# A change to a kernel

A Trainium2 kernel in raw Bass. Each change is traced through the code before it is run; then its result is given, and at the end why.

## The inputs

From the reference program:

~~~python
D_MODEL = 1024
BATCH = 1
SEQ = 256
DEPTH = 1
M_HEADS = 4
M_DQK = 128
M_DV = 128
M_CHUNK = 64
CONV_W = 4
F_HEADS = 8
F_DH = 64
Q_BLOCK = 128
N_EXPERTS = 32
TOP_K = 4
D_FF = D_MODEL
SWIGLU_ALPHA = 1.702
SWIGLU_LIMIT = 7.0
MOE_BLOCK = 256
DN_ALPHA = (2.0 * DEPTH) ** 0.25
DN_BETA = (8.0 * DEPTH) ** -0.25
LN_EPS = 1e-5
M_W = M_HEADS * M_DV
F_W = F_HEADS * F_DH
MQK_W = 2 * M_HEADS * M_DQK
MQK_OFF = 0
MV_OFF = MQK_OFF + MQK_W
MO_OFF = MV_OFF + M_W
MI_OFF = MO_OFF + M_W
MF_OFF = MI_OFF + M_HEADS
FQ_OFF = MF_OFF + M_HEADS
FK_OFF = FQ_OFF + F_W
FV_OFF = FK_OFF + F_W
FF_OFF = FV_OFF + F_W
GM_OFF = FF_OFF + F_HEADS
GF_OFF = GM_OFF + D_MODEL
IN_COLS = GF_OFF + D_MODEL
SPLIT_IDX = (MV_OFF, MO_OFF, MI_OFF, MF_OFF, FQ_OFF, FK_OFF, FV_OFF, FF_OFF, GM_OFF, GF_OFF)
kernel_name = "hybrid_mlstm_fox_moe_deepnorm"
_drawn_inputs = setup_inputs
def setup_inputs(seed: int = 0) -> dict:
    key = jax.random.key(seed)
    ks = jax.random.split(key, 20)
    L, D, E, F = DEPTH, D_MODEL, N_EXPERTS, D_FF
    def nrm(k, shape, scale):
        return jax.random.normal(k, shape, jnp.float32) * scale
    col_scale = np.ones((IN_COLS,), np.float32)
    col_scale[MV_OFF:MV_OFF + M_W] = DN_BETA
    col_scale[FV_OFF:FV_OFF + F_W] = DN_BETA
    b_off = np.zeros((IN_COLS,), np.float32)
    b_off[MF_OFF:MF_OFF + M_HEADS] = np.linspace(3.0, 6.0, M_HEADS)
    b_off[FF_OFF:FF_OFF + F_HEADS] = np.linspace(1.0, 5.0, F_HEADS)
    x = nrm(ks[0], (BATCH, SEQ, D), 1.0)
    w_in = nrm(ks[1], (L, D, IN_COLS), D ** -0.5) * jnp.asarray(col_scale)
    b_in = nrm(ks[2], (L, IN_COLS), 0.02) + jnp.asarray(b_off)
    m_conv_w = nrm(ks[3], (L, CONV_W, MQK_W), CONV_W ** -0.5)
    m_conv_b = nrm(ks[4], (L, MQK_W), 0.02)
    m_norm_g = 1.0 + nrm(ks[5], (L, M_W), 0.02)
    w_bm = nrm(ks[6], (L, M_W, D), DN_BETA * M_W ** -0.5)
    w_bf = nrm(ks[7], (L, F_W, D), DN_BETA * F_W ** -0.5)
    w_o = nrm(ks[8], (L, D, D), DN_BETA * D ** -0.5)
    ln1_g = 1.0 + nrm(ks[9], (L, D), 0.02)
    ln1_b = nrm(ks[10], (L, D), 0.02)
    w_router = nrm(ks[11], (L, D, E), D ** -0.5)
    b_router = nrm(ks[12], (L, E), 0.01)
    w_gu = nrm(ks[13], (L, E, D, 2 * F), DN_BETA * D ** -0.5)
    b_gu = nrm(ks[14], (L, E, 2 * F), 0.02)
    w_dn = nrm(ks[15], (L, E, F, D), DN_BETA * F ** -0.5)
    b_dn = nrm(ks[16], (L, E, D), 0.02)
    ln2_g = 1.0 + nrm(ks[17], (L, D), 0.02)
    ln2_b = nrm(ks[18], (L, D), 0.02)
    return {"x": x, "w_in": w_in, "b_in": b_in, "m_conv_w": m_conv_w, "m_conv_b": m_conv_b,
            "m_norm_g": m_norm_g, "w_bm": w_bm, "w_bf": w_bf, "w_o": w_o,
            "ln1_g": ln1_g, "ln1_b": ln1_b, "w_router": w_router, "b_router": b_router,
            "w_gu": w_gu, "b_gu": b_gu, "w_dn": w_dn, "b_dn": b_dn,
            "ln2_g": ln2_g, "ln2_b": ln2_b}
def setup_inputs(seed=0):
    import zlib
    import numpy as np
    out = dict(_drawn_inputs(seed))
    spreads = {}
    factors = {'m_conv_b': 8.0,
     'm_norm_g': 31.057,
     'b_router': 6.943,
     'b_gu': 8.0,
     'b_dn': 6.31,
     'ln2_g': 23.808,
     'ln2_b': 24.01,
     'w_bf': 3.361}
    for name, (base, spread) in spreads.items():
        noise = np.random.default_rng([zlib.crc32(name.encode()), seed]).standard_normal(out[name].shape)
        drawn = base * np.exp(spread * noise) if base else spread * noise
        out[name] = __import__('jax').numpy.asarray(drawn.astype(out[name].dtype))
    for name, factor in factors.items():
        out[name] = (out[name] * factor).astype(out[name].dtype)
    return out
~~~

## The kernel

This version passes the check below. Parts that the changes do not touch are left out, as marked.

~~~python
from contextlib import ExitStack
import concourse.bass as bass
from concourse import mybir
F32 = mybir.dt.float32
BF16 = mybir.dt.bfloat16
F32R = mybir.dt.float32r
I32 = mybir.dt.int32
U32 = mybir.dt.uint32
ALU = mybir.AluOpType
ACT = mybir.ActivationFunctionType
AX = mybir.AxisListType
P = 128
D = 1024
T = 256
TT = T // P
KC = D // P
M_HEADS, M_D = 4, 128
F_HEADS, F_D = 8, 64
CONV_W = 4
E = 32
TOP_K = 4
D_FF = 1024
SLOTS = 64
MAX_ITEMS = T * TOP_K // SLOTS + E - 1
ITEMS = MAX_ITEMS + 1
GATHER_FIRST = 7
ALPHA = 2.0 ** 0.25
LN_EPS = 1e-5
SW_ALPHA, SW_LIMIT = 1.702, 7.0
NEG = -1e30
MQK, MV, MO, MI, MF, FQ, FK, FV, FF, GM, GF = 0, 1024, 1536, 2048, 2052, 2056, 2568, 3080, 3592, 3600, 4624
GROUPS = [MQK, MQK + 512, MV, FQ, FK, FV, MO, GM, GM + 512, GF, GF + 512]
TOKEN_MAJOR = {2, 5}
W_B0, W_B1, W_O0, W_O1, WO_MID = 11, 12, 13, 14, 15
RAW_REGIONS = 3
REGIONS = 6
RWORDS = KC * 512
ARENA = 9372
SLOT_WORDS = 2 * D_FF
SLOTS_E = 12
HALF = SLOTS_E // 2
THIRD = HALF * SLOT_WORDS
GU_SLOTS = KC
SPLITS = 4
TAIL = ["Y0", "Y1", "Y2", "O0", "Y3", "O1", "Y4", "O2", "Y5", "O3", "Y6", "Y7", "O4", "O5", "O6", "O7"]
TAIL_AT = 4 * len(GROUPS)
N_SPLIT = TAIL_AT + len(TAIL)
BLOCK_UNIT, BLOCK_BANK = [], []
# ... lines 49 to 55 left out
def tail_unit(name):
    return TAIL_AT + TAIL.index(name)
def last_unit(n):
    return 4 * n + 3 if n < 11 else tail_unit({W_B0: "Y3", W_B1: "Y7", W_O0: "O3", W_O1: "O7"}[n])
UNITS = [(1, [2 * u, 2 * u + 1]) for u in range(4)] + [(0, [0, 1, 2, 3]), (0, [4, 5, 6, 7])]
STEPS = [
# ... lines 62 to 64 left out
V_STEPS = [
# ... lines 66 to 68 left out
PARAM_ROWS = dict(mqk=0, mo=8, fq=12, fk=16, gm=20, gf=28, cw=36, cb=68, ng=76)
N_PARAM = 80
def build(nc, x, w_in, b_in, m_conv_w, m_conv_b, m_norm_g, w_bm, w_bf, w_o, ln1_g, ln1_b,
          w_router, b_router, w_gu, b_gu, w_dn, b_dn, ln2_g, ln2_b, out):
    with ExitStack() as ctx:
        def sb(name, shape, dt=F32):
            return ctx.enter_context(nc.sbuf_tensor(name, shape, dt))
        def sem(name):
            return ctx.enter_context(nc.semaphore(name))
        bank = [ctx.enter_context(nc.psum_tensor(f"bank{b}", [P, 512], F32)) for b in range(8)]
        with ExitStack() as early:
            early.enter_context(nc.sbuf_tensor("below_split", [P, 2 * THIRD], F32))
            split = early.enter_context(nc.sbuf_tensor("split", [P, THIRD], F32R))
        with ExitStack() as early:
            early.enter_context(nc.sbuf_tensor("below_heads", [P, THIRD - 4096], F32))
            heads_split = early.enter_context(nc.sbuf_tensor("heads_split", [P, 4096], F32R))
        ring = sb("ring", [P, 3 * THIRD])
        first = ring[:, 0:THIRD]
        arena = sb("arena", [P, ARENA])
        place, at = [first], [0]
        def parts(words, n, t):
            w = n * t
            return [words[:, k * w:(k + 1) * w].rearrange("p (b t) -> p b t", t=t) for k in range(2)]
        x_hi, x_lo = parts(split[:, 0:2 * KC * T], KC, T)
        y_hi, y_lo = x_hi, x_lo
        w_split = [split[:, 2 * KC * T + 2 * KC * P * k:2 * KC * T + 2 * KC * P * (k + 1)] for k in range(SPLITS)]
        wo_mid = sb("wo_mid", [P, 2 * D])
        hm_hi, hm_lo = parts(heads_split[:, 0:2048], 4, T)
        hf_hi, hf_lo = parts(heads_split[:, 2048:4096], 4, T)
        def region(n):
            o = THIRD + (n % RAW_REGIONS) * RWORDS
            return ring[:, o:o + RWORDS]
        def raw_pieces(k):
# ... lines 102 to 113 left out
        def split_pieces(k, part):
            w = w_split[k % SPLITS][:, part * KC * P:(part + 1) * KC * P]
            if k < TAIL_AT and k // 4 in TOKEN_MAJOR:
                return [w.rearrange("p (c n) -> p c n", n=512)]
            if k < TAIL_AT or TAIL[k - TAIL_AT][0] == "Y":
                return [w.rearrange("p (c n) -> p c n", n=P)]
            return [w]
        def slot(half, k):
            o = half % 3 * THIRD + k % HALF * SLOT_WORDS
            return ring[:, o:o + SLOT_WORDS]
        h = sb("h", [P, TT, D])
# ... lines 125 to 137 left out
        def take(words):
            at[0] += words
            return place[0][:, at[0] - words:at[0]]
        pt_words = take(6 * 512)
        PT = pt_words.rearrange("p (u n) -> p u n", n=512)
# ... lines 143 to 159 left out
        hfT = fqT
        assert at[0] == 4 * SLOT_WORDS
        qk = take(2048).rearrange("p (b t) -> p b t", t=T)
        fkz = take(2048).rearrange("p (b t) -> p b t", t=T)
        assert at[0] == THIRD
        place[0], at[0] = arena, 0
        ln_g, ln_b = wo_mid[:, 0:D], wo_mid[:, D:2 * D]
        moe_at = at[0]
        gm = take(2048).rearrange("p (b t) -> p b t", t=T)
        gf = take(2048).rearrange("p (b t) -> p b t", t=T)
        mo = take(1024).rearrange("p (b t) -> p b t", t=T)
        hmT = mo
        hT = gf
        moe_end, route_at = at[0], at[0]
        vm = take(TT * M_HEADS * (M_D + 1)).rearrange("p (a h d) -> p a h d", a=TT, h=M_HEADS)
        fv = take(TT * 512).rearrange("p (a n) -> p a n", a=TT)
# ... lines 176 to 178 left out
        row_mid = take(T).bitcast(BF16)
        route_end = at[0]
        rowpack = take(T)
        upad = take(2 * (T + 4)).rearrange("p (b t) -> p b t", b=2)
# ... lines 183 to 185 left out
        rrec = small[:, 64:96]
        msum = small[:, 96:128]
        hstat = small[:, 128:128 + 16]
        hrstd = small[:, 144:152]
        rden = small[:, 152:160]
        bn6 = small[:, 160:160 + 24]
        lstat = small[:, 184:184 + 4]
        lrstd = small[:, 188:190]
        colT = take(TT * 64).rearrange("p (a r) -> p a r", a=TT)
        em = take(8).rearrange("p (a h) -> p a h", a=TT)
        assert at[0] <= ARENA, at[0]
        at[0] = moe_at
        xgT = take(512).rearrange("p (c s) -> p c s", s=SLOTS)
        glu, sig, lin, half_act, act = (take(512) for _ in range(5))
        actT = take(512).rearrange("p (c s) -> p c s", s=P)
        ydn = take(512)
        pick = take(TT * SLOTS).rearrange("p (a s) -> p a s", a=TT)
        gated = take(TT * P).rearrange("p (a s) -> p a s", a=TT)
        gatedT = take(TT * P).rearrange("p (a t) -> p a t", a=TT)
        selb_w = take(SLOTS // 2)
        assert at[0] <= moe_end
        selb = selb_w.bitcast(BF16)[0:96, :]
        at[0] = route_at
        lg = take(TT * E).rearrange("p (a e) -> p a e", a=TT)
        br = take(E)
        top8 = take(TT * 8).rearrange("p (a k) -> p a k", a=TT)
        idx8 = take(TT * 8).rearrange("p (a k) -> p a k", a=TT)
        idxf = take(TT * 8).rearrange("p (a k) -> p a k", a=TT)
        ntop = take(2)
        gsum = take(2)
        mask = take(TT * E).rearrange("p (a e) -> p a e", a=TT)
        gexp = take(TT * E).rearrange("p (a e) -> p a e", a=TT)
        gpg = take(TT * 64).rearrange("p (a r) -> p a r", a=TT)
        gpgT = take(T).rearrange("p (a t) -> p a t", a=TT)[0:64]
        iota_e = take(E)
        iota_slot = take(SLOTS)
        iota_item = take(ITEMS)
        item_off = take(ITEMS)
        cnt = take(1)
        nb = take(1)
        st_col = take(1)
        start_sb = take(E)
        ownT = take(ITEMS)
        own = take(ITEMS)
        local = take(TT * ITEMS).rearrange("p (a i) -> p a i", a=TT)
        igate = take(TT * ITEMS).rearrange("p (a i) -> p a i", a=TT)
        slot1 = take(TT * E).rearrange("p (a e) -> p a e", a=TT)
        assert at[0] <= route_end, (at[0], route_end)
        mask3 = sb("mask3", [P, TT, 3, E], BF16)
        nbb = sb("nbb", [96, 1], BF16)
        nbB = sb("nbB", [32, P], BF16)
        table = upad.rearrange("p b t -> p (b t)")[0:1, :].bitcast(I32)
        items_end = table[:, 0:E + 1]
        last_item = table[:, E + 1:2 * E + 1]
        x_in = sem("x_in"); wg_in = sem("wg_in"); par_in = sem("par_in"); gb_in = sem("gb_in")
        bias_in = sem("bias_in"); vb_in = sem("vb_in"); wr_in = sem("wr_in"); br_in = sem("br_in")
        ln1_in = sem("ln1_in"); ln2_in = sem("ln2_in")
        blk_in = [sem(f"blk_in{n}") for n in range(16)]
        half_in = [sem(f"half_in{b}") for b in range(2)]
        hi_sb = sem("hi_sb"); lo_sb = sem("lo_sb"); unit_used = sem("unit_used")
        slot_in = [sem(f"slot_in{k}") for k in range(SLOTS_E)]
        out_done = sem("out_done")
        consts = sem("consts"); pool_chain = sem("pool_chain"); wg_zero = sem("wg_zero")
# ... lines 249 to 256 left out
        x_hi_sb = sem("x_hi_sb"); x_lo_sb = sem("x_lo_sb"); xT_a = sem("xT_a"); hf_hi_sb = sem("hf_hi_sb")
        hf_lo_sb = sem("hf_lo_sb"); hm_hi_sb = sem("hm_hi_sb"); hm_lo_sb = sem("hm_lo_sb"); par_sb = sem("par_sb"); u_sb = sem("u_sb"); qk_sb = sem("qk_sb")
        proj_sb = sem("proj_sb"); logexp = sem("logexp"); z_sb = sem("z_sb"); rows_sb = sem("rows_sb")
        col_sb = sem("col_sb"); em_sb = sem("em_sb"); row3_sb = sem("row3_sb"); conv_sb = sem("conv_sb"); tap_sb = sem("tap_sb"); csig = sem("csig")
        max_sb = sem("max_sb"); exp_sb = sem("exp_sb"); prob_sb = sem("prob_sb"); PT_sb = sem("PT_sb")
        hf_sb = sem("hf_sb"); dec_sb = sem("dec_sb"); ptm_sb = sem("ptm_sb"); num_sb = sem("num_sb")
        hvar = sem("hvar"); heads_stat = sem("heads_stat"); hstd = sem("hstd"); hn_sb = sem("hn_sb"); gates_sig = sem("gates_sig"); hm_sb = sem("hm_sb")
        y_sb = sem("y_sb"); y_sum = sem("y_sum"); y_hi_sb = sem("y_hi_sb"); var1 = sem("var1"); std1 = sem("std1"); h1_sb = sem("h1_sb")
        hT_a = sem("hT_a"); lgmax = sem("lgmax"); gexp_sb = sem("gexp_sb")
        mask_sb = sem("mask_sb"); nb_sb = sem("nb_sb"); gpg_sb = sem("gpg_sb"); gpgT_sb = sem("gpgT_sb"); own_sb = sem("own_sb")
        tables = sem("tables")
        v_chain = sem("v_chain"); a_chain = sem("a_chain")
        pick_sb = sem("pick_sb"); gated_sb = sem("gated_sb"); selb_sb = sem("selb_sb")
        glu_sb = sem("glu_sb"); sig_sb = sem("sig_sb"); act_sb = sem("act_sb"); moe_v = sem("moe_v")
        xg_sb = sem("xg_sb"); actT_sb = sem("actT_sb"); gatedT_sb = sem("gatedT_sb"); ydn_sb = sem("ydn_sb")
        var2 = sem("var2"); std2 = sem("std2"); fin_sb = sem("fin_sb")
        def chunks(w):
            return w.rearrange("(c p) n -> p c n", p=P)
        def rows(v):
            return v.rearrange("(r p) -> r p", p=P)
        win = w_in[0]
        bin_ = b_in[0]
        block = ctx.enter_context(nc.Block())
        @block.sync
        def _(sp):
            for tt in range(TT):
                sp.dma_start(h[:, tt, :], x[0, tt * P:(tt + 1) * P, :]).then_inc(x_in, 16)
            def load_block(n):
                if n == WO_MID:
                    sp.dma_start(wo_mid[:, :].rearrange("p (c n) -> p c n", n=D), chunks(w_o[0][512:768, :])).then_inc(blk_in[n], 16)
                elif n == W_O1:
# ... lines 288 to 325 left out
            def load_when_split(n):
                sp.wait_ge(lo_sb, last_unit(n - RAW_REGIONS) + 1)
                load_block(n)
# ... lines 329 to 333 left out
            sp.dma_start(br, b_router[0:1, :].to_broadcast([P, E])).then_inc(br_in, 16)
            def load_slot(k, e, half):
                dst = slot(half, k)
                if k < GU_SLOTS:
                    src = w_gu[0, e, k * P:(k + 1) * P, :] if isinstance(e, int) else \
                        w_gu[0][bass.ds(e, 1), k * P:(k + 1) * P, :].rearrange("a p n -> p (a n)")
                    sp.dma_start(dst, src).then_inc(slot_in[k], 16)
                else:
                    f0 = (k - GU_SLOTS) * 2 * P
                    src = chunks(w_dn[0, e, f0:f0 + 2 * P, :]) if isinstance(e, int) else \
                        w_dn[0][bass.ds(e, 1), f0:f0 + 2 * P, :].rearrange("a (c p) n -> p (a c) n", p=P)
                    sp.dma_start(dst.rearrange("p (c n) -> p c n", n=D), src).then_inc(slot_in[k], 16)
# ... lines 346 to 371 left out
            sp.wait_ge(tables, 1)
            def load_half(e, loaded, first, half, e_last):
                last = sp.value_load(last_item[0:1, bass.ds(e_last, 1)], min_val=0, max_val=MAX_ITEMS - 1)
                for k in range(first, first + HALF):
                    sp.wait_ge(slot_in[k], loaded)
                for k in range(first, first + HALF):
                    sp.wait_ge(released, last * SLOTS_E + ((k + HALF) % SLOTS_E + 1))
                    load_slot(k, e, half)
# ... lines 380 to 394 left out
            def link(ins):
                count[0] += 1
                ins.then_inc(pool_chain, 1)
                pool.wait_ge(pool_chain, count[0])
# ... lines 399 to 455 left out
        def _(pe):
            def transposes(src, banks, done, idn=ident):
                for g in range(4):
                    for c in range(2):
                        for tt in range(TT):
                            last = pe.transpose(bank[banks[g]][:, (c * TT + tt) * P:(c * TT + tt + 1) * P],
                                                src[:, tt, (2 * g + c) * P:(2 * g + c + 1) * P], idn[:, :])
                    last.then_inc(done, 1)
            def keep_busy(n, b):
                for _ in range(n):
                    pe.matmul(bank[b][:, 0:P], identb[:, :], ones_b[:, :], start=True, stop=True)
# ... lines 467 to 469 left out
            def product(out, stationary, moving, start, stop):
                (s_hi, s_lo), (m_hi, m_lo) = stationary, moving
                pe.matmul(out, s_hi, m_hi, start=start, stop=False)
                pe.matmul(out, s_hi, m_lo, start=False, stop=False)
                return pe.matmul(out, s_lo, m_hi, start=False, stop=stop)
# ... lines 475 to 536 left out
            def turn(u):
                pe.wait_ge(prob_sb, u + 1)
                if u >= 2:
                    pe.wait_ge(PT_sb, u - 1)
                for j in range(4):
                    last = pe.transpose(bank[4 + u % 2][:, j * P:(j + 1) * P], pr[:, u % 2, j * P:(j + 1) * P], ident[:, :])
                last.then_inc(T_ps, 1)
# ... lines 544 to 557 left out
            def decay(hd):
# ... lines 559 to 568 left out
                pe.matmul(bank[3][:, 0:T], qk[:, 4 + hd, 0:P], qk[:, hd, :], start=True, stop=True)
                pe.matmul(bank[3][:, T:T + P], qk[:, 4 + hd, P:T], qk[:, hd, P:T], start=True, stop=True).then_inc(B_ps, 1)
            def numerators(hd):
                pe.wait_ge(ptm_sb, hd + 1)
                if hd < 2:
                    pe.wait_ge(PT_sb, 5 + hd)
                if hd >= 2:
                    pe.wait_ge(num_sb, hd - 1)
                o = bank[4 + hd % 2]
                w = ptm[:, hd % 2, :]
                pe.matmul(o[:, 0:M_D + 1], w[:, 0:P], vm[:, 0, hd, :], start=True, stop=True)
                pe.matmul(o[:, T:T + M_D + 1], w[:, P:T], vm[:, 0, hd, :], start=True, stop=False)
                pe.matmul(o[:, T:T + M_D + 1], w[:, T:T + P], vm[:, 1, hd, :], start=False, stop=True).then_inc(N_ps, 1)
            kinds = {"S": scores, "T": turn, "V": values, "B": decay, "N": numerators}
            for k, steps in enumerate(STEPS):
# ... lines 584 to 609 left out
            def mix(c, tt, j):
                w = [split_pieces(tail_unit(f"O{c}"), part)[0][:, j * 512:(j + 1) * 512] for part in range(2)]
                return product(bank[2 * tt + j][:, :], [y[:, c, tt * P:(tt + 1) * P] for y in (y_hi, y_lo)], w,
                               c == 0, c == KC - 1)
            def mix_both(c):
                if c == 0:
                    pe.wait_ge(proj_sb, 32)
                    pe.wait_ge(hm_sb, 2)
                pe.wait_ge(lo_sb, tail_unit(f"O{c}") + 1)
                pe.wait_ge(y_sb, c + 1)
                for tt in range(TT):
                    for j in range(2):
                        last = mix(c, tt, j)
                last.then_inc(unit_used, 1)
# ... lines 624 to 654 left out
            def open_sums(tt):
                for j in range(2):
                    pe.matmul(bank[4 + 2 * tt + j][:, :], aident[:, :], h[:, tt, j * 512:(j + 1) * 512],
                              start=True, stop=False, skip_group_check=True)
            open_sums(0)
            keep_busy(10, 2)
            for tt in range(TT):
                pe.wait_ge(mask_sb, tt + 1)
                pe.matmul(bank[3][0:96, 0:1], mask3[:, tt, :, :].rearrange("p g e -> p (g e)"), ones_b[:, 0:1],
                          start=(tt == 0), stop=(tt == TT - 1)).then_inc(cnt_ps, 1)
            pe.matmul(bank[2][:, 0:E], below[:, :], mask3[:, 0, 0, :], start=True, stop=True)
            pe.matmul(bank[2][:, E:2 * E], ones_b[:, :], mask3[:, 0, 0, :], start=True, stop=False)
            pe.matmul(bank[2][:, E:2 * E], below[:, :], mask3[:, 1, 0, :], start=False, stop=True).then_inc(cnt_ps, 1)
            open_sums(1)
            keep_busy(6, 0)
            pe.wait_ge(nb_sb, 1)
            pe.matmul(bank[1][0:96, 1:2], upto3[:, :, :].rearrange("p g e -> p (g e)"), nbb[0:32, :], start=True, stop=True)
            pe.matmul(bank[3][0:1, 0:E], nbb[0:32, :], upto3[:, 0, :], start=True, stop=True)
            pe.matmul(bank[0][:, 0:E], nbB[:, :], start64[:, :], start=True, stop=True).then_inc(end_ps, 1)
            keep_busy(6, 2)
            pe.wait_ge(gpg_sb, 1)
# ... lines 676 to 681 left out
            for tt in range(TT):
                pe.matmul(bank[1][:, tt * ITEMS:(tt + 1) * ITEMS], gpgT[0:32, tt, :], own[0:32, :], start=True, stop=True)
                last = pe.matmul(bank[2][:, tt * ITEMS:(tt + 1) * ITEMS], gpgT[32:64, tt, :], own[32:64, :],
                                 start=True, stop=True)
            last.then_inc(item_ps, 1)
            def gather(chunks=range(KC)):
                for c in chunks:
                    for tt in range(TT):
                        last = pe.matmul(bank[3][:, c * SLOTS:(c + 1) * SLOTS], h[:, tt, c * P:(c + 1) * P],
                                         pick[:, tt, :], start=(tt == 0), stop=(tt == TT - 1))
                if chunks[-1] == KC - 1:
                    last.then_inc(xg_ps, 1)
            def scatter(tile_done=None):
                for tt in range(TT):
                    for j in range(2):
                        last = pe.matmul(bank[4 + 2 * tt + j][:, :], gatedT[64 * j:64 * j + 64, tt, :],
                                         ydn[64 * j:64 * j + 64, :], start=False, stop=False, skip_group_check=True)
                    if tile_done is not None:
                        last.then_inc(tile_done, 1)
            pe.wait_ge(tables, 1)
            n = pe.value_load(items_end[0:1, E:E + 1], min_val=E, max_val=MAX_ITEMS)
            keep_busy(20, 3)
            pe.wait_ge(pick_sb, 1)
            gather()
            pe.wait_ge(xg_ps, 1)
            keep_busy(12, 0)
            def expert(e, third):
                begin, end = (pe.value_load(items_end[0:1, bass.ds(e + k, 1)], min_val=k, max_val=MAX_ITEMS) for k in range(2))
                with pe.Fori(begin, end) as i:
                    pe.wait_ge(xg_sb, i + 1)
                    pe.wait_ge(actT_sb, i + 1)
                    pe.wait_ge(gatedT_sb, i + 1)
                    for k in range(GU_SLOTS):
                        if k == GU_SLOTS // 2:
                            pe.wait_ge(ydn_sb, i + 1)
                            scatter()
                        pe.wait_ge(slot_in[k], e * 16 + 16)
                        for b in range(2):
                            for j in range(2):
                                o = D_FF * b + 512 * j
                                last = pe.matmul(bank[b][64 * j:64 * j + 64, :], xgT[:, k, :], slot(2 * third + k // HALF, k)[:, o:o + 512],
                                                 start=(k == 0), stop=(k == GU_SLOTS - 1))
                        last.then_inc(released, 1)
                        if k == GU_SLOTS - 2:
                            pe.wait_ge(selb_sb, i + 1)
                            for b in range(2):
                                for j in range(2):
                                    o = D_FF * b + 512 * j
                                    pe.matmul(bank[b][64 * j:64 * j + 64, :], selb, bias3[:, o:o + 512],
                                              start=False, stop=False)
                    pe.wait_ge(pick_sb, i + 2)
                    gather(range(GATHER_FIRST))
                    pe.wait_ge(act_sb, i + 1)
                    for q in range(4):
                        last = pe.transpose(bank[0][:, q * P:(q + 1) * P], act[:, q * P:(q + 1) * P], ident[:, :])
                    last.then_inc(tr_ps, 1)
                    gather(range(GATHER_FIRST, KC))
                    pe.wait_ge(gated_sb, i + 1)
                    for tt in range(TT):
                        last = pe.transpose(bank[1][:, tt * P:(tt + 1) * P], gated[:, tt, :], ident[:, :])
                    last.then_inc(gates_ps, 1)
                    for j in range(2):
                        o = 2 * D + 512 * j
                        pe.matmul(bank[2][64 * j:64 * j + 64, :], selb, bias3[:, o:o + 512], start=True, stop=False)
                    pe.wait_ge(actT_sb, i + 2)
                    for k in range(GU_SLOTS, SLOTS_E):
                        pe.wait_ge(slot_in[k], e * 16 + 16)
                        for c in range(2):
                            f = 2 * (k - GU_SLOTS) + c
                            for j in range(2):
                                last = pe.matmul(bank[2][64 * j:64 * j + 64, :],
                                                 actT[:, f % 4, 64 * (f // 4):64 * (f // 4) + 64],
                                                 slot(2 * third + k // HALF, k)[:, c * D + 512 * j:c * D + 512 * j + 512],
                                                 start=False, stop=(f == KC - 1))
                        last.then_inc(released, 1)
            with pe.Fori(0, E // 3) as t:
                for step in range(3):
                    expert(t * 3 + step, step)
            for e in range(E - E % 3, E):
                expert(e, e % 3)
            pe.wait_ge(ydn_sb, n + 1)
            scatter(final_ps)
        @block.scalar
        def _(sc):
            count = [0]
            def link(ins):
                count[0] += 1
                ins.then_inc(a_chain, 1)
                sc.wait_ge(a_chain, count[0])
            def split_high(k):
                n, pieces = raw_pieces(k)
                if n == 0:
                    sc.wait_ge(half_in[k // 2], 16)
                elif k == TAIL_AT or raw_pieces(k - 1)[0] != n:
                    sc.wait_ge(blk_in[n], 32 if n in (W_B0, W_B1) else 16)
                if k >= SPLITS:
                    sc.wait_ge(unit_used, k - SPLITS + 1)
                for src, dst in zip(pieces, split_pieces(k, 0)):
                    last = sc.copy(dst, src)
                last.then_inc(hi_sb, 1)
            for g in range(4):
                sc.wait_ge(xT_ps, g + 1)
                sc.copy(x_hi[:, 2 * g:2 * g + 2, :], bank[4 + g][:, :].rearrange("p (c t) -> p c t", t=T)).then_inc(x_hi_sb, 1)
                if g % 2:
                    split_high(g // 2)
            for g in range(4):
                sc.wait_ge(x_lo_sb, g + 1)
                sc.copy(hT[:, 2 * g:2 * g + 2, :], bank[4 + g][:, :].rearrange("p (c t) -> p c t", t=T)).then_inc(xT_a, 1)
            for k in range(2, SPLITS):
                split_high(k)
            def conv_sigmoid(b):
                sc.wait_ge(conv_sb, b + 1)
                if b >= 2:
                    sc.wait_ge(qk_sb, b - 1)
                sc.activation(sg_c[:, b % 2, :], cv[:, b % 2, :], ACT.Sigmoid).then_inc(csig, 1)
# ... lines 797 to 824 left out
            def softmax_exp(u):
                tt, heads = UNITS[u]
                n = (tt + 1) * P
                sc.wait_ge(max_sb, u + 1)
                if u >= 2:
                    sc.wait_ge(T_ps, u - 1)
                for j in range(len(heads)):
                    last = sc.activation(pr[:, u % 2, j * n:(j + 1) * n], bank[2 + u % 2][:, j * n:(j + 1) * n], ACT.Exp,
                                         bias=negmax[:, 4 * u + j:4 * u + j + 1],
                                         accum_out=rsum[:, 4 * u + j:4 * u + j + 1])
                last.then_inc(exp_sb, 1)
            def decay_exp(hd):
                sc.wait_ge(B_ps, hd + 1)
                if hd >= 2:
                    sc.wait_ge(ptm_sb, hd - 1)
                for s, (o, n) in enumerate(((0, T), (T, P))):
                    sc.activation(dec[:, hd % 2, o:o + n], bank[2][:, o:o + n], ACT.Exp,
                                  bias=colT[:, s, hd:hd + 1]).then_inc(dec_sb, 1)
            def open_gate(g, blocks):
                sc.wait_ge(proj_sb, blocks)
                sc.activation(g, g, ACT.Sigmoid).then_inc(gates_sig, 1)
            for k, steps in enumerate(STEPS):
# ... lines 847 to 854 left out
                if k == 17:
                    for b in range(2):
                        sc.wait_ge(hm_sb, b + 1)
                        sc.copy(hm_hi[:, 2 * b:2 * b + 2, :], hmT[:, 2 * b:2 * b + 2, :]).then_inc(hm_hi_sb, 1)
                split_high(24 + k + SPLITS)
                if k == 13:
                    sc.wait_ge(hf_sb, 4)
                    sc.copy(hf_hi, hfT).then_inc(hf_hi_sb, 1)
                    open_gate(mo, 16)
                if k == 14:
# ... lines 865 to 870 left out
            for t, name in enumerate(TAIL):
                if t + SPLITS < len(TAIL):
                    split_high(TAIL_AT + t + SPLITS)
                if name[0] == "Y":
                    f = int(name[1])
                    sc.wait_ge(y_sum, f + 1)
                    sc.copy(y_hi[:, f, :], gm[:, f, :]).then_inc(y_hi_sb, 1)
            def first_std(tt):
                sc.wait_ge(var1, tt + 1)
                sc.activation(lrstd[:, tt:tt + 1], lrstd[:, tt:tt + 1], ACT.Sqrt).then_inc(std1, 1)
            first_std(0)
            for tt in range(TT):
                for g in range(2):
                    sc.wait_ge(hT_ps, 2 * tt + g + 1)
                    sc.copy(hT[:, 4 * g:4 * g + 4, tt * P:(tt + 1) * P],
                            bank[4 + 2 * tt + g][:, :].rearrange("p (c t) -> p c t", t=P)).then_inc(hT_a, 1)
                if tt == 0:
                    first_std(1)
            for tt in range(TT):
                sc.wait_ge(lgmax, tt + 1)
                sc.activation(gexp[:, tt, :], lg[:, tt, :], ACT.Exp, bias=ntop[:, tt:tt + 1]).then_inc(gexp_sb, 1)
            sc.wait_ge(tables, 1)
            n = sc.value_load(items_end[0:1, E:E + 1], min_val=E, max_val=MAX_ITEMS)
            def take_tokens():
                sc.copy(xgT, bank[3][:, :].rearrange("p (c s) -> p c s", s=SLOTS)).then_inc(xg_sb, 1)
            sc.wait_ge(xg_ps, 1)
            take_tokens()
            with sc.Fori(0, n) as i:
                sc.wait_ge(glu_sb, i + 1)
                sc.activation(sig, glu, ACT.Sigmoid, scale=SW_ALPHA).then_inc(sig_sb, 1)
                sc.wait_ge(xg_ps, i + 2)
                take_tokens()
                sc.wait_ge(gates_ps, i + 1)
                sc.copy(gatedT, bank[1][:, 0:T].rearrange("p (a t) -> p a t", a=TT)).then_inc(gatedT_sb, 1)
                sc.wait_ge(released, i * SLOTS_E + SLOTS_E)
                sc.copy(ydn, bank[2][:, :]).then_inc(ydn_sb, 1)
            for tt in range(TT):
                sc.wait_ge(var2, tt + 1)
                sc.activation(lrstd[:, tt:tt + 1], lrstd[:, tt:tt + 1], ACT.Sqrt).then_inc(std2, 1)
        @block.vector
        def _(v):
            count = [0]
            def link(ins):
                count[0] += 1
                ins.then_inc(v_chain, 1)
                v.wait_ge(v_chain, count[0])
            def split_low(k):
                v.wait_ge(hi_sb, k + 1)
                for src, hi, lo in zip(raw_pieces(k)[1], split_pieces(k, 0), split_pieces(k, 1)):
                    last = v.tensor_tensor(lo, src, hi.bitcast(F32), ALU.subtract)
                last.then_inc(lo_sb, 1)
            for g in range(4):
                v.wait_ge(x_hi_sb, g + 1)
                v.tensor_tensor(x_lo[:, 2 * g:2 * g + 2, :], bank[4 + g][:, :].rearrange("p (c t) -> p c t", t=T),
                                x_hi[:, 2 * g:2 * g + 2, :].bitcast(F32), ALU.subtract).then_inc(x_lo_sb, 1)
                if g % 2:
                    split_low(g // 2)
# ... lines 928 to 933 left out
            def gate_inputs():
                v.wait_ge(gate_ps, 1)
                v.wait_ge(gb_in, 48)
                link(v.tensor_scalar(z, bank[2][0:64, 0:T], gbias[0:64, :], None, ALU.add))
                v.scalar_tensor_tensor(out=ln1p, in0=z, scalar=-1.0, in1=z, op0=ALU.mult, op1=ALU.min).then_inc(z_sb, 1)
                v.tensor_scalar(gate_in[0:4, :], bank[2][64:68, 0:T], gbias[64:68, :], None, ALU.add)
            def gate_rows(step):
                if step == 0:
                    v.wait_ge(logexp, 1)
                    link(v.scalar_tensor_tensor(out=logf, in0=z, scalar=0.0, in1=ln1p, op0=ALU.min, op1=ALU.subtract))
                    v.wait_ge(consts, 2)
                    link(v.tensor_tensor_scan(z, ones256, logf, 0.0, ALU.mult, ALU.add))
                else:
                    link(v.tensor_tensor(rowpack[0:4, :], gate_in[0:4, :], z[0:4, :], ALU.subtract))
                    link(v.tensor_tensor_scan(ln1p[0:4, :], rowpack[0:4, :], rowpack[0:4, :], 0.0, ALU.max, ALU.max))
                    v.tensor_scalar(rowM[0:4, :], ln1p[0:4, :], -1.0, None, ALU.mult)
                    v.scalar_tensor_tensor(out=rowpack[32:36, :], in0=z[0:4, :], scalar=-1.0, in1=ln1p[0:4, :],
                                           op0=ALU.mult, op1=ALU.subtract)
                    v.tensor_scalar(rowF[0:8, :], z[32:40, :], -1.0, None, ALU.mult).then_inc(rows_sb, 1)
            def row_parts(step):
                if step == 0:
                    v.wait_ge(rows_sb, 1)
                    link(v.tensor_copy(row3[0:8, :], rows_MF[0:8, :]))
                    link(v.tensor_tensor(rows_MF[0:8, :], rows_MF[0:8, :], row3[0:8, :], ALU.subtract))
                    link(v.tensor_copy(row_mid[0:8, :], rows_MF[0:8, :]))
                else:
                    v.tensor_copy(row3[32:40, :], row_mid[0:8, :])
                    link(v.tensor_tensor(rows_MF[0:8, :], rows_MF[0:8, :], row_mid[0:8, :], ALU.subtract))
                    v.tensor_copy(row3[64:72, :], rows_MF[0:8, :]).then_inc(row3_sb, 1)
            def conv(b):
                v.wait_ge(tap_sb, b + 1)
                cw = PARAM_ROWS["cw"]
                u, o = upad[:, b % 2, :], cv[:, b % 2, :]
                for j in range(1, CONV_W):
                    w = param[:, cw + 8 * j + b:cw + 8 * j + b + 1]
                    last = v.scalar_tensor_tensor(out=o, in0=u[:, j:j + T], scalar=w, in1=o, op0=ALU.mult, op1=ALU.add)
                    if j < CONV_W - 1:
                        link(last)
                last.then_inc(conv_sb, 1)
            def silu(b):
                v.wait_ge(csig, b + 1)
                v.scalar_tensor_tensor(out=qk[:, b, :], in0=cv[:, b % 2, :], scalar=1.0 if b < 4 else M_D ** -0.5,
                                       in1=sg_c[:, b % 2, :], op0=ALU.mult, op1=ALU.mult).then_inc(qk_sb, 1)
# ... lines 977 to 982 left out
            for k in range(8, 24):
# ... lines 984 to 993 left out
                elif 16 <= k < 20:
                    for j in range(2):
                        r = slice(64 * j, 64 * j + 64)
                        last = v.tensor_scalar(fkz[r, 2 * b + j, :], bank[b % 2][r, 0:T], param[r, 16 + b:17 + b], None, ALU.add)
                    last.then_inc(proj_sb, 1)
# ... lines 999 to 1011 left out
            def row_max(u):
                tt, heads = UNITS[u]
                k = len(heads)
                v.wait_ge(S_ps, u + 1)
                link(v.tensor_reduce(negmax[:, 4 * u:4 * u + k],
                                     bank[2 + u % 2][:, :].rearrange("p (k n) -> p k n", k=k), AX.X, ALU.max))
                v.tensor_scalar(negmax[:, 4 * u:4 * u + k], negmax[:, 4 * u:4 * u + k], -1.0, None, ALU.mult).then_inc(max_sb, 1)
            def normalise(u):
                tt, heads = UNITS[u]
                k = len(heads)
                v.wait_ge(exp_sb, u + 1)
                r = rrec[:, 4 * u:4 * u + k]
                link(v.reciprocal(r, rsum[:, 4 * u:4 * u + k]))
                pp = pr[:, u % 2, :].rearrange("p (k n) -> p k n", k=k)
                v.tensor_tensor(pp, pp, r.unsqueeze(2).to_broadcast([P, k, 512 // k]), ALU.mult).then_inc(prob_sb, 1)
            def take_turned(u):
                v.wait_ge(T_ps, u + 1)
                if u == 0:
                    v.wait_ge(bias3_done, 1)
                v.tensor_copy(PT[:, u, :], bank[4 + u % 2][:, :]).then_inc(PT_sb, 1)
            def take_values(pair):
                v.wait_ge(V_ps, pair + 1)
                v.tensor_copy(hfT[:, pair, :], bank[6 + pair % 2][:, 0:T]).then_inc(hf_sb, 1)
            def weigh(hd):
                v.wait_ge(dec_sb, 2 * hd + 2)
                if hd >= 2:
                    v.wait_ge(N_ps, hd - 1)
                v.tensor_tensor(ptm[:, hd % 2, :], bank[3][:, 0:384], dec[:, hd % 2, :], ALU.mult).then_inc(ptm_sb, 1)
# ... lines 1040 to 1063 left out
            for k, steps in enumerate(V_STEPS):
# ... lines 1065 to 1079 left out
                if k == 18:
                    for b in range(2):
                        v.wait_ge(hm_hi_sb, b + 1)
                        v.tensor_tensor(hm_lo[:, 2 * b:2 * b + 2, :], hmT[:, 2 * b:2 * b + 2, :],
                                        hm_hi[:, 2 * b:2 * b + 2, :].bitcast(F32), ALU.subtract).then_inc(hm_lo_sb, 1)
                v.wait_ge(unit_used, 24 + k + 1)
                v.tensor_scalar(dest[k], bank[k % 2][:, 0:T], param[:, pcol[k]:pcol[k] + 1], None, ALU.add).then_inc(proj_sb, 1)
# ... lines 1087 to 1089 left out
                if k == 13:
                    v.wait_ge(hstd, 1)
                    link(v.reciprocal(hrstd, hrstd))
                    for tt in range(TT):
                        for hd in range(M_HEADS):
                            j = tt * M_HEADS + hd
                            last = v.tensor_scalar(hml[:, tt, hd, :], hml[:, tt, hd, :], hstat[:, 2 * j:2 * j + 1],
                                                   hrstd[:, j:j + 1], ALU.subtract, ALU.mult)
                    last.then_inc(hn_sb, 1)
                if k == 15:
                    v.wait_ge(hf_hi_sb, 1)
                    v.tensor_tensor(hf_lo, hfT, hf_hi.bitcast(F32), ALU.subtract).then_inc(hf_lo_sb, 1)
            def merge(f):
                v.wait_ge(unit_used, tail_unit(f"Y{f}") + 1)
                v.wait_ge(gates_sig, 5 if f >= 4 else 4)
                v.tensor_tensor(gm[:, f, :], bank[4 + f % 2][:, 0:T], gm[:, f, :], ALU.mult)
                link(v.tensor_tensor(gf[:, f, :], bank[6 + f % 2][:, 0:T], gf[:, f, :], ALU.mult))
                v.tensor_tensor(gm[:, f, :], gm[:, f, :], gf[:, f, :], ALU.add).then_inc(y_sum, 1)
            def merge_low(f):
                v.wait_ge(y_hi_sb, f + 1)
                v.tensor_tensor(y_lo[:, f, :], gm[:, f, :], y_hi[:, f, :].bitcast(F32), ALU.subtract).then_inc(y_sb, 1)
            for t, name in enumerate(TAIL):
                if name[0] == "Y":
# ... lines 1113 to 1117 left out
            for tt in range(TT):
# ... lines 1119 to 1128 left out
                link(v.scalar_tensor_tensor(out=h[:, tt, :], in0=h[:, tt, :], scalar=lstat[:, 2 * tt:2 * tt + 1], in1=ln_g,
                                            op0=ALU.subtract, op1=ALU.mult))
                v.wait_ge(std1, tt + 1)
                link(v.reciprocal(lrstd[:, tt:tt + 1], lrstd[:, tt:tt + 1]))
                for j in range(2):
                    cols = slice(j * 512, (j + 1) * 512)
                    v.scalar_tensor_tensor(out=h[:, tt, cols], in0=h[:, tt, cols], scalar=lrstd[:, tt:tt + 1],
                                           in1=ln_b[:, cols], op0=ALU.mult, op1=ALU.add).then_inc(h1_sb, 1)
# ... lines 1137 to 1168 left out
            link(v.tensor_copy(cnt[0:96, :], bank[1][0:96, 1:2]))
            link(v.tensor_tensor(st_col[0:96, :], cnt[0:96, :], nb[0:96, :], ALU.subtract))
            link(v.tensor_scalar(ownT[0:96, :], iota_item[0:96, :], cnt[0:96, :], None, ALU.is_lt))
            v.scalar_tensor_tensor(out=own[0:96, :], in0=iota_item[0:96, :], scalar=st_col[0:96, :],
# ... lines 1173 to 1179 left out
            link(v.tensor_tensor(local, bank[1][:, 0:TT * ITEMS].rearrange("p (a i) -> p a i", a=TT),
                                 item_off.unsqueeze(1).to_broadcast([P, TT, ITEMS]), ALU.subtract))
            def pick_tokens(i):
                for tt in range(TT):
                    last = v.tensor_scalar(pick[:, tt, :], iota_slot, local[:, tt, bass.ds(i, 1)], None, ALU.is_equal)
                last.then_inc(pick_sb, 1)
            def gate_tokens(i):
                for tt in range(TT):
                    for j in range(2):
                        last = v.tensor_scalar(gated[:, tt, 64 * j:64 * j + 64], iota_slot, local[:, tt, bass.ds(i, 1)],
                                               igate[:, tt, bass.ds(i, 1)], ALU.is_equal, ALU.mult)
                last.then_inc(gated_sb, 1)
            def select_bias(i):
                v.tensor_scalar(selb, ones_b[0:96, 0:SLOTS], own[0:96, bass.ds(i, 1)], None, ALU.mult).then_inc(selb_sb, 1)
            v.wait_ge(own_sb, 1)
            v.wait_ge(tables, 1)
            n = v.value_load(items_end[0:1, E:E + 1], min_val=E, max_val=MAX_ITEMS)
            pick_tokens(0)
            link(v.tensor_copy(igate, bank[2][:, 0:TT * ITEMS].rearrange("p (a i) -> p a i", a=TT)))
            gate_tokens(0)
            select_bias(0)
            v.memset(ydn, 0.0).then_inc(ydn_sb, 1)
            v.memset(gatedT, 0.0).then_inc(gatedT_sb, 1)
            v.memset(actT, 0.0).then_inc(actT_sb, 1)
            with v.Fori(0, n) as i:
                v.wait_ge(xg_ps, i + 1)
                pick_tokens(i + 1)
                v.wait_ge(released, i * SLOTS_E + GU_SLOTS)
                v.tensor_scalar(glu, bank[0][:, :], SW_LIMIT, None, ALU.min).then_inc(glu_sb, 1)
                v.tensor_scalar(lin, bank[1][:, :], SW_LIMIT, -SW_LIMIT, ALU.min, ALU.max).then_inc(moe_v, 1)
                v.wait_ge(moe_v, i * 2 + 1)
                v.scalar_tensor_tensor(out=half_act, in0=lin, scalar=1.0, in1=glu, op0=ALU.add, op1=ALU.mult).then_inc(moe_v, 1)
                v.wait_ge(moe_v, i * 2 + 2)
                v.wait_ge(sig_sb, i + 1)
                v.tensor_tensor(act, half_act, sig, ALU.mult).then_inc(act_sb, 1)
                v.wait_ge(tr_ps, i + 1)
                v.tensor_copy(actT, bank[0][:, :].rearrange("p (c s) -> p c s", s=P)).then_inc(actT_sb, 1)
                v.wait_ge(gates_ps, i + 1)
                gate_tokens(i + 1)
                v.wait_ge(released, i * SLOTS_E + SLOTS_E)
                select_bias(i + 1)
            def second_statistics(tt):
                v.wait_ge(final_ps, tt + 1)
                for j in range(2):
                    last = v.bn_stats(bn6[:, 12 * tt + 6 * j:12 * tt + 6 * j + 6], bank[4 + 2 * tt + j][:, :])
                link(last)
                link(v.bn_aggr(lstat[:, 2 * tt:2 * tt + 2], bn6[:, 12 * tt:12 * tt + 12]))
                v.tensor_scalar(lrstd[:, tt:tt + 1], lstat[:, 2 * tt + 1:2 * tt + 2], LN_EPS, None, ALU.add).then_inc(var2, 1)
            def second_norm(tt):
                for j in range(2):
                    cols = slice(j * 512, (j + 1) * 512)
                    last = v.scalar_tensor_tensor(out=h[:, tt, cols], in0=bank[4 + 2 * tt + j][:, :],
                                                  scalar=lstat[:, 2 * tt:2 * tt + 1], in1=ln_g[:, cols],
                                                  op0=ALU.subtract, op1=ALU.mult)
                link(last)
                v.wait_ge(std2, tt + 1)
                link(v.reciprocal(lrstd[:, tt:tt + 1], lrstd[:, tt:tt + 1]))
                for j in range(2):
                    cols = slice(j * 512, (j + 1) * 512)
                    v.scalar_tensor_tensor(out=h[:, tt, cols], in0=h[:, tt, cols], scalar=lrstd[:, tt:tt + 1],
                                           in1=ln_b[:, cols], op0=ALU.mult, op1=ALU.add).then_inc(fin_sb, 1)
# ... lines 1241 to 1244 left out
NAMES = ["x", "w_in", "b_in", "m_conv_w", "m_conv_b", "m_norm_g", "w_bm", "w_bf", "w_o", "ln1_g", "ln1_b",
         "w_router", "b_router", "w_gu", "b_gu", "w_dn", "b_dn", "ln2_g", "ln2_b"]
def kernel(**inputs):
    import concourse.bacc as bacc
    import numpy as np
    from concourse.bass_utils import run_bass_kernel_spmd
    nc = bacc.Bacc("TRN2", target_bir_lowering=False, num_devices=1)
    arrays, args = {}, {}
    for name in NAMES:
        a = np.ascontiguousarray(inputs[name])
        arrays[f"in_{name}"] = a
        args[name] = nc.dram_tensor(f"in_{name}", a.shape, mybir.dt.from_np(a.dtype), kind="ExternalInput").ap()
    out = nc.dram_tensor("out_h", (1, T, D), F32, kind="ExternalOutput").ap()
# ... lines 1258 to 1261 left out
~~~

## The check

Each version is built for the chip and then run in the instruction-level simulator with its race detector on. The run must end, and the outputs must be finite and agree with the reference within bounds. A version can fail by a data race, a semaphore race, a deadlock, NaN or inf, wrong values, a read of memory that it has not written, or a refusal by the build. The simulator fills memory that was never written with NaN and refuses most reads of bytes that still belong to an earlier tile.

## Change 1, to the kernel above

~~~diff
--- before.py
+++ after.py
@@ -82,6 +82,9 @@
         with ExitStack() as early:
             early.enter_context(nc.sbuf_tensor("below_heads", [P, THIRD - 4096], F32))
             heads_split = early.enter_context(nc.sbuf_tensor("heads_split", [P, 4096], F32R))
+        with ExitStack() as early:
+            early.enter_context(nc.sbuf_tensor("below_arena", [P, 3 * THIRD], F32))
+            arena_split = early.enter_context(nc.sbuf_tensor("arena_split", [P, ARENA], F32R))
         ring = sb("ring", [P, 3 * THIRD])
         first = ring[:, 0:THIRD]
         arena = sb("arena", [P, ARENA])
@@ -198,10 +201,12 @@
         xgT = take(512).rearrange("p (c s) -> p c s", s=SLOTS)
         glu, sig, lin, half_act, act = (take(512) for _ in range(5))
         actT = take(512).rearrange("p (c s) -> p c s", s=P)
-        ydn = take(512)
+        ydn_hi = arena_split[:, at[0]:at[0] + 512]
+        take(512)
         pick = take(TT * SLOTS).rearrange("p (a s) -> p a s", a=TT)
         gated = take(TT * P).rearrange("p (a s) -> p a s", a=TT)
-        gatedT = take(TT * P).rearrange("p (a t) -> p a t", a=TT)
+        gatedT_hi = arena_split[:, at[0]:at[0] + TT * P].rearrange("p (a t) -> p a t", a=TT)
+        take(TT * P)
         selb_w = take(SLOTS // 2)
         assert at[0] <= moe_end
         selb = selb_w.bitcast(BF16)[0:96, :]
@@ -230,6 +235,9 @@
         local = take(TT * ITEMS).rearrange("p (a i) -> p a i", a=TT)
         igate = take(TT * ITEMS).rearrange("p (a i) -> p a i", a=TT)
         slot1 = take(TT * E).rearrange("p (a e) -> p a e", a=TT)
+        ydn_lo = arena_split[:, at[0]:at[0] + 512]
+        gatedT_lo = arena_split[:, at[0] + 512:at[0] + 512 + TT * P].rearrange("p (a t) -> p a t", a=TT)
+        take(512 + TT * P)
         assert at[0] <= route_end, (at[0], route_end)
         mask3 = sb("mask3", [P, TT, 3, E], BF16)
         nbb = sb("nbb", [96, 1], BF16)
@@ -269,6 +277,7 @@
         pick_sb = sem("pick_sb"); gated_sb = sem("gated_sb"); selb_sb = sem("selb_sb")
         glu_sb = sem("glu_sb"); sig_sb = sem("sig_sb"); act_sb = sem("act_sb"); moe_v = sem("moe_v")
         xg_sb = sem("xg_sb"); actT_sb = sem("actT_sb"); gatedT_sb = sem("gatedT_sb"); ydn_sb = sem("ydn_sb")
+        gatedT_lo_sb = sem("gatedT_lo_sb"); ydn_lo_sb = sem("ydn_lo_sb")
         var2 = sem("var2"); std2 = sem("std2"); fin_sb = sem("fin_sb")
         def chunks(w):
             return w.rearrange("(c p) n -> p c n", p=P)
@@ -694,8 +703,10 @@
             def scatter(tile_done=None):
                 for tt in range(TT):
                     for j in range(2):
-                        last = pe.matmul(bank[4 + 2 * tt + j][:, :], gatedT[64 * j:64 * j + 64, tt, :],
-                                         ydn[64 * j:64 * j + 64, :], start=False, stop=False, skip_group_check=True)
+                        half = slice(64 * j, 64 * j + 64)
+                        for g, y in ((gatedT_hi, ydn_hi), (gatedT_hi, ydn_lo), (gatedT_lo, ydn_hi)):
+                            last = pe.matmul(bank[4 + 2 * tt + j][:, :], g[half, tt, :], y[half, :],
+                                             start=False, stop=False, skip_group_check=True)
                     if tile_done is not None:
                         last.then_inc(tile_done, 1)
             pe.wait_ge(tables, 1)
@@ -710,10 +721,10 @@
                 with pe.Fori(begin, end) as i:
                     pe.wait_ge(xg_sb, i + 1)
                     pe.wait_ge(actT_sb, i + 1)
-                    pe.wait_ge(gatedT_sb, i + 1)
+                    pe.wait_ge(gatedT_lo_sb, i + 1)
                     for k in range(GU_SLOTS):
                         if k == GU_SLOTS // 2:
-                            pe.wait_ge(ydn_sb, i + 1)
+                            pe.wait_ge(ydn_lo_sb, i + 1)
                             scatter()
                         pe.wait_ge(slot_in[k], e * 16 + 16)
                         for b in range(2):
@@ -759,7 +770,7 @@
                     expert(t * 3 + step, step)
             for e in range(E - E % 3, E):
                 expert(e, e % 3)
-            pe.wait_ge(ydn_sb, n + 1)
+            pe.wait_ge(ydn_lo_sb, n + 1)
             scatter(final_ps)
         @block.scalar
         def _(sc):
@@ -901,9 +912,9 @@
                 sc.wait_ge(xg_ps, i + 2)
                 take_tokens()
                 sc.wait_ge(gates_ps, i + 1)
-                sc.copy(gatedT, bank[1][:, 0:T].rearrange("p (a t) -> p a t", a=TT)).then_inc(gatedT_sb, 1)
+                sc.copy(gatedT_hi, bank[1][:, 0:T].rearrange("p (a t) -> p a t", a=TT)).then_inc(gatedT_sb, 1)
                 sc.wait_ge(released, i * SLOTS_E + SLOTS_E)
-                sc.copy(ydn, bank[2][:, :]).then_inc(ydn_sb, 1)
+                sc.copy(ydn_hi, bank[2][:, :]).then_inc(ydn_sb, 1)
             for tt in range(TT):
                 sc.wait_ge(var2, tt + 1)
                 sc.activation(lrstd[:, tt:tt + 1], lrstd[:, tt:tt + 1], ACT.Sqrt).then_inc(std2, 1)
@@ -1198,8 +1209,10 @@
             link(v.tensor_copy(igate, bank[2][:, 0:TT * ITEMS].rearrange("p (a i) -> p a i", a=TT)))
             gate_tokens(0)
             select_bias(0)
-            v.memset(ydn, 0.0).then_inc(ydn_sb, 1)
-            v.memset(gatedT, 0.0).then_inc(gatedT_sb, 1)
+            v.memset(ydn_hi, 0.0).then_inc(ydn_sb, 1)
+            v.memset(ydn_lo, 0.0).then_inc(ydn_lo_sb, 1)
+            v.memset(gatedT_hi, 0.0).then_inc(gatedT_sb, 1)
+            v.memset(gatedT_lo, 0.0).then_inc(gatedT_lo_sb, 1)
             v.memset(actT, 0.0).then_inc(actT_sb, 1)
             with v.Fori(0, n) as i:
                 v.wait_ge(xg_ps, i + 1)
@@ -1216,8 +1229,13 @@
                 v.tensor_copy(actT, bank[0][:, :].rearrange("p (c s) -> p c s", s=P)).then_inc(actT_sb, 1)
                 v.wait_ge(gates_ps, i + 1)
                 gate_tokens(i + 1)
+                v.wait_ge(gatedT_sb, i + 2)
+                v.tensor_tensor(gatedT_lo, bank[1][:, 0:T].rearrange("p (a t) -> p a t", a=TT), gatedT_hi.bitcast(F32),
+                                ALU.subtract).then_inc(gatedT_lo_sb, 1)
                 v.wait_ge(released, i * SLOTS_E + SLOTS_E)
                 select_bias(i + 1)
+                v.wait_ge(ydn_sb, i + 2)
+                v.tensor_tensor(ydn_lo, bank[2][:, :], ydn_hi.bitcast(F32), ALU.subtract).then_inc(ydn_lo_sb, 1)
             def second_statistics(tt):
                 v.wait_ge(final_ps, tt + 1)
                 for j in range(2):
~~~

### Trace

1. The diff, in order.
 - A third `early` stack: `below_arena` of 3*THIRD words, then `arena_split` `[P, ARENA]` in F32R.
 - `ydn` and `gatedT` become `ydn_hi` and `gatedT_hi`, F32R views at the same arena offsets.
 - `ydn_lo` (512 words) and `gatedT_lo` (256 words) are taken after `slot1` in the route area.
 - Two semaphores: `gatedT_lo_sb`, `ydn_lo_sb`.
 - `scatter` issues three F32R matmuls per (tt, j) into banks 4..7.
 - PE waits move to the `_lo_sb` semaphores: two in `expert`, one before the final scatter.
 - ScalarE copies banks 1 and 2 into the hi views.
 - VectorE: four memsets instead of two, plus two subtracts per item reading banks 1 and 2.

2. Does `arena_split` lie exactly on `arena`? THIRD = 6*2048 = 12288 words, so `below_arena` is 36864 words, the size of `ring`. `ring` and `arena` are allocated next, from the point to which the early stacks returned. The two bases agree, as `split` and `heads_split` rely on for `ring`. The end is (36864+9372)*4 = 184944 bytes, under the usable partition size. The early tensors are released, so they add nothing.

3. Offsets in the MoE area. From `moe_at` = 0: xgT to 512, five buffers to 3072, actT to 3584, ydn_hi 3584..4096, pick to 4224, gated to 4480, gatedT_hi 4480..4736, selb to 4768. `moe_end` = 2048+2048+1024 = 5120. `ydn_hi` uses `at[0]` before its `take(512)`, and likewise `gatedT_hi`, so each names the words it reserves.

4. Does the route area hold 768 more words? ITEMS = 48.
 - 64+32+16*3+2+2 = 148 through gsum.
 - mask, gexp, gpg, gpgT: 64+64+128+256, giving 660.
 - iota_e, iota_slot, iota_item, item_off: 32+64+48+48, giving 852.
 - cnt, nb, st_col, start_sb: 35, giving 887.
 - ownT, own: 96; local, igate: 192; slot1: 64, giving 1239.
 - The new 768 gives 2007.

 Printed room: vm 1032 + fv 1024 + row_mid 256 = 2312, before the hidden takes. The assertion holds.

5. Whose bytes were 6359..7127? They lie in `fv` (6152..7176). The attention values product reads `fv`, and VectorE waits on `V_ps` in `take_values` long before these memsets. No other route name reaches there. The old residents are finished on an ordered path.

6. First writers. The four memsets write hi and lo in full and bring each of the four semaphores to 1. PE at i = 0 waits `gatedT_lo_sb` >= 1 and, at k = 4, `ydn_lo_sb` >= 1. Are the hi memsets covered, with the direct hi waits gone? Each hi memset precedes its lo memset on VectorE, whose queue the Trainium skill's PSUM page calls strict FIFO; the completion increment on the later memset stands behind the earlier one, and `pick_tokens` signals two writes by its last increment in the same manner. No unwritten operand reaches the first scatter.

7. Counts for gates.
 - Item 0: PE transposes into bank 1 and raises `gates_ps` to 1. ScalarE copies to `gatedT_hi`, `gatedT_sb` = 2. VectorE waits `gatedT_sb` >= 0+2, then subtracts, `gatedT_lo_sb` = 2. PE at item 1 needs `gatedT_lo_sb` >= 2 before its k = 0 matmul writes bank 1.
 - Item 20: `gatedT_sb` = 22, VectorE waits 22, `gatedT_lo_sb` = 22, PE at item 21 waits 22.
 - Last item n-1: both reach n+1.

 Could ScalarE and VectorE collide on bank 1? VectorE's read follows the copy's completion. Could PE overwrite it early? After the gates transposes PE writes only bank 2 in that item, and bank 1 comes back behind the lo wait.

8. Counts for ydn.
 - Item 0: `released` reaches 12, ScalarE copies bank 2 to `ydn_hi`, `ydn_sb` = 2. VectorE waits 2, subtracts, `ydn_lo_sb` = 2. PE at item 1, k = 4, waits `ydn_lo_sb` >= 2, then scatters; it writes bank 2 (the selb matmul) only later.
 - Item 20 gives 22; after item n-1 the value is n+1, which the final `wait_ge(ydn_lo_sb, n + 1)` needs.

 The final scatter also reads both gate buffers: gatedT_lo was written earlier on VectorE, and gatedT_hi was observed by VectorE before that. Bank 2 is never shared by two engines at once.

9. Overwrites. ScalarE writes `gatedT_hi` at item i after `gates_ps` i+1. PE issues those transposes after scatter i, and MATMULs complete in program order by the TensorE page. VectorE's item i-1 read of `gatedT_hi` ended before PE passed `gatedT_lo_sb` >= i+1. For `ydn_hi`, `released` 12i+12 stands behind PE's `ydn_lo_sb` >= i+1. VectorE's lo writes follow the hi signals, hence the same scatter. All four buffers are free when rewritten.

10. Semaphore ambiguity? `gatedT_sb` and `ydn_sb` have two incrementing engines. ScalarE's first increment of `gatedT_sb` depends on PE passing `gatedT_lo_sb` >= 1, behind the VectorE hi memset; that of `ydn_sb` depends on `released`, behind PE's `ydn_lo_sb` >= 1. The order is fixed. The lo semaphores have one engine.

11. Cycle? In item i PE completes gather, transposes and down matmuls needing from VectorE `actT_sb`, `gated_sb`, `act_sb`, `pick_sb`, none of them produced after a new wait of the same trip. VectorE's wait on `gatedT_sb` needs only ScalarE's take_tokens and copy, fed by PE. Its wait on `ydn_sb` needs `released` 12i+12, and `select_bias(i+1)` precedes it. PE stops at item i+1 until both subtracts come, and nothing before them needs PE there.

12. Operands. Scatter uses K = 64 at partitions 0 or 64, 128 output partitions, N = 512 in one bank, both operands F32R. The three products of one j share a row tile and bank; the other j targets a different bank, so row tiles do not meet in a bank. `start=False` adds onto `open_sums`. The subtracts have one PSUM input and one SBUF input, and a 4-byte SBUF output. hi*hi + hi*lo + lo*hi is the `product` scheme, leaving a negligible lo*lo term.

13. Is a memset with an F32R output accepted? The visible passing lines write F32R through copies and subtracts only. Zero is exact under any rounding, and the word is 4 bytes. The Trainium skill does not say whether the build limits memset dtypes; this remains the open risk.

14. Weighing. Addresses, counts, bank sharing and buffer reuse all close. The riskiest new access is VectorE's read of bank 2 beside ScalarE's copy and PE's next use, closed by `v.wait_ge(ydn_sb, i + 2)` and `pe.wait_ge(ydn_lo_sb, i + 1)`. The residual doubt is a refusal of the F32R memset by the build; on the printed lines a pass is forecast.

Verdict before the run: it passes the check (chance of passing: 66 in 100).

### Result

The version was refused by the build.

~~~text
AssertionError: memset: ap has dtype dt.float32r, which MEMSET cannot write (the compiler back end fails NEFF generation with NCC_IXCG864, an ISA check); memset a float32 bitcast of the access pattern instead, ap.bitcast(dt.float32), which fills it with the constant's float32 bits (a float32r matmul truncates the low 12 mantissa bits of whatever the tile holds)
  line 1276, in kernel: build(nc, out=out, **args)
  line 921, in build: @block.vector
  line 1212, in _: v.memset(ydn_hi, 0.0).then_inc(ydn_sb, 1)
~~~

## Trying a fix

Step 13 named this risk: line 1212 of `build` issues `v.memset(ydn_hi, 0.0)` on an F32R view, and the message says MEMSET cannot write float32r. The memsets of `ydn_lo`, `gatedT_hi` and `gatedT_lo` share the slip, so all four need the F32 bitcast.

~~~diff
--- before.py
+++ after.py
@@ -1210,8 +1210,8 @@
             gate_tokens(0)
             select_bias(0)
-            v.memset(ydn_hi, 0.0).then_inc(ydn_sb, 1)
-            v.memset(ydn_lo, 0.0).then_inc(ydn_lo_sb, 1)
-            v.memset(gatedT_hi, 0.0).then_inc(gatedT_sb, 1)
-            v.memset(gatedT_lo, 0.0).then_inc(gatedT_lo_sb, 1)
+            v.memset(ydn_hi.bitcast(F32), 0.0).then_inc(ydn_sb, 1)
+            v.memset(ydn_lo.bitcast(F32), 0.0).then_inc(ydn_lo_sb, 1)
+            v.memset(gatedT_hi.bitcast(F32), 0.0).then_inc(gatedT_sb, 1)
+            v.memset(gatedT_lo.bitcast(F32), 0.0).then_inc(gatedT_lo_sb, 1)
             v.memset(actT, 0.0).then_inc(actT_sb, 1)
             with v.Fori(0, n) as i:
~~~

The four memsets now write float32 words over the same bytes, and the bits of 0.0 lose nothing when a float32r matmul truncates them. `hf_hi.bitcast(F32)` already shows the bitcast of a three-dimensional view. Addresses, increments and waits stay as they were. The remaining risk is a later refusal or race in the scatter matmuls or the subtracts, which the build's early stop had hidden. The counts traced for them close, so a pass is likely. Chance of passing: 86 in 100.

The patched version passed the check.

The run confirms that all four memsets, written through `.bitcast(F32)`, are accepted and that nothing the early stop had hidden fails the check; the patched version was not run on a chip. The patch cures the fault: the same words are still cleared to zero, each semaphore still rises by 1, and it adds no wait and gives up no part of the change. No run tested the four bitcasts separately.

## Why change 1 failed

The deciding rule comes from the build's message: a memset may not have a `float32r` output, whatever value it writes, though it may fill the same words through a float32 view.

In the passing kernel `v.memset(ydn, 0.0)` and `v.memset(gatedT, 0.0)` stood in the same place. What protected them was the dtype: both tiles were taken from `arena`, which `sb` allocates with its default `F32`.

On a chip. The build refuses this version, so no program exists and nothing reaches a chip.

The trace in hindsight. Step 13 reached the deciding place and left it open: "Is a memset with an F32R output accepted?" It even recorded that the visible passing lines write F32R "through copies and subtracts only". It then reasoned that "Zero is exact under any rounding, and the word is 4 bytes". That argues about the value and the word size, while the build judges the output dtype of the instruction. Step 14 then forecast a pass over this doubt.

Step 12, headed "Operands", checked the matmuls and the subtracts but not the memsets. Step 6 treated the memsets only as first writers. The diff showed the warning: the two memsets that the kernel already had changed their output from `F32` words of `arena` to `F32R` words of `arena_split`.

The recounted numbers hold: 1239 and 2007 words, and 184944 bytes. The trace named no second fault, and the patched version's pass showed none.

To carry over. When a change moves a buffer to a `float32r` view, check every instruction that writes it, its initial clear included, for whether that instruction may write the dtype; a harmless value such as zero does not make the output dtype legal.
